# Last feed-forward down projection split into two token halves, with output transposes, evacuation and stores overlapped

A Trainium2 kernel in raw Bass, reviewed for correctness before it was run.

## The reference

~~~python
import jax, jax.numpy as jnp
from jax import lax
import numpy as np
D_MODEL = 1024
BATCH = 1
SEQ = 512
DEPTH = 2
GRID_W = 64
CTX_LEN = 256
N_MIXERS = 3
N_MOD = 9
D_FF = 2816
EPS = 1e-6
N_FOURIER_GROUPS = 4
D_CONV = D_MODEL
CONV_K = 31
N_HEADS = 16
HEAD_DIM = D_MODEL // N_HEADS
WIN_R = 8
WIN_C = 16
Q_BLOCK_C = 16
K_BAND_C = 32
N_COL_BLOCKS = GRID_W // Q_BLOCK_C
NEG_INF = -1e30
N_LAYERS_A = len(range(0, DEPTH, N_MIXERS))
N_LAYERS_B = len(range(1, DEPTH, N_MIXERS))
N_LAYERS_C = len(range(2, DEPTH, N_MIXERS))
kernel_name = "hybrid_fnet_conformer_natten_prefix_dit"
def rms_norm(x):
    xf = x.astype(jnp.float32)
    return (xf * lax.rsqrt(jnp.mean(xf * xf, axis=-1, keepdims=True) + EPS)).astype(x.dtype)
def head_rms_norm(t, gain):
    tf = t.astype(jnp.float32)
    return (tf * lax.rsqrt(jnp.mean(tf * tf, axis=-1, keepdims=True) + EPS)).astype(t.dtype) * gain
def modulate(h, shift, scale):
    return h * (1 + scale) + shift
def swiglu(h, w_in, w_out):
    g, u = jnp.split(h @ w_in, 2, axis=-1)
    return (jax.nn.silu(g) * u) @ w_out
def fourier_mix(h, w_out, b_out):
    b, l, d = h.shape
    hg = h.astype(jnp.float32).reshape(b, l, N_FOURIER_GROUPS, d // N_FOURIER_GROUPS)
    f = jnp.fft.fft2(hg, axes=(1, 3), norm="ortho").real
    return f.reshape(b, l, d).astype(h.dtype) @ w_out + b_out
def conformer_conv(h, w_in, b_in, w_dw, b_dw, ln_g, ln_b, w_out, b_out):
    a, g = jnp.split(h @ w_in + b_in, 2, axis=-1)
    u = a * jax.nn.sigmoid(g)
    u = lax.conv_general_dilated(
        u, w_dw[:, None, :], window_strides=(1,),
        padding=[(CONV_K // 2, CONV_K // 2)],
        dimension_numbers=("NWC", "WIO", "NWC"),
        feature_group_count=D_CONV) + b_dw
    uf = u.astype(jnp.float32)
    mu = jnp.mean(uf, axis=-1, keepdims=True)
    var = jnp.mean(jnp.square(uf - mu), axis=-1, keepdims=True)
    u = ((uf - mu) * lax.rsqrt(var + EPS)).astype(u.dtype) * ln_g + ln_b
    return jax.nn.silu(u) @ w_out + b_out
def neighbourhood_attention(a, ac, w_qkv, q_gain, k_gain, rpb, w_o, ctx_out):
    b, l, d = a.shape
    rows = l // GRID_W
    kr = min(WIN_R, rows)
    n_lat = kr * K_BAND_C
    scale = HEAD_DIM ** -0.5
    H, hd, ncb, qbc, kbc = N_HEADS, HEAD_DIM, N_COL_BLOCKS, Q_BLOCK_C, K_BAND_C
    q, k, v = jnp.split(a @ w_qkv, 3, axis=-1)
    q = head_rms_norm(q.reshape(b, l, H, hd), q_gain)
    k = head_rms_norm(k.reshape(b, l, H, hd), k_gain)
    v = v.reshape(b, l, H, hd)
    qc_, kc, vc = jnp.split(ac @ w_qkv, 3, axis=-1)
    n_ctx = ac.shape[1]
    kc = head_rms_norm(kc.reshape(b, n_ctx, H, hd), k_gain)
    vc = vc.reshape(b, n_ctx, H, hd)
    jb = np.arange(ncb)
    band0 = np.clip(jb * qbc - WIN_C // 2, 0, GRID_W - kbc)
    band_cols = band0[:, None] + np.arange(kbc)
    q_cols = jb[:, None] * qbc + np.arange(qbc)
    win0 = np.clip(q_cols - WIN_C // 2, 0, GRID_W - WIN_C)
    kcol = band_cols[:, None, None, :]
    w0 = win0[:, :, None, None]
    col_ok = np.broadcast_to((kcol >= w0) & (kcol < w0 + WIN_C), (ncb, qbc, kr, kbc)).reshape(ncb, qbc, n_lat)
    dc_idx = np.broadcast_to(np.clip(kcol - q_cols[:, :, None, None] + WIN_C - 1, 0, 2 * WIN_C - 2),
                             (ncb, qbc, kr, kbc))
    q_grid = q.reshape(b, rows, ncb, qbc, H, hd)
    k_grid = k.reshape(b, rows, GRID_W, H, hd)
    v_grid = v.reshape(b, rows, GRID_W, H, hd)
    def row_block(r):
        rs = jnp.clip(r - kr // 2, 0, rows - kr)
        q_r = lax.dynamic_index_in_dim(q_grid, r, axis=1, keepdims=False)
        def band(t):
            t = lax.dynamic_slice_in_dim(t, rs, kr, axis=1)[:, :, band_cols]
            return jnp.moveaxis(t, 2, 1).reshape(b, ncb, n_lat, H, hd)
        k_r, v_r = band(k_grid), band(v_grid)
        dr_idx = (rs - r + WIN_R - 1) + jnp.arange(kr)
        bias = rpb[:, dr_idx[None, None, :, None], dc_idx].reshape(H, ncb, qbc, n_lat).astype(jnp.float32)
        s_lat = jnp.einsum('bjqhd,bjnhd->bhjqn', q_r, k_r).astype(jnp.float32) * scale + bias
        s_lat = jnp.where(col_ok, s_lat, NEG_INF)
        s_ctx = jnp.einsum('bjqhd,bchd->bhjqc', q_r, kc).astype(jnp.float32) * scale
        p = jax.nn.softmax(jnp.concatenate([s_lat, s_ctx], axis=-1), axis=-1).astype(v.dtype)
        return (jnp.einsum('bhjqn,bjnhd->bjqhd', p[..., :n_lat], v_r)
                + jnp.einsum('bhjqc,bchd->bjqhd', p[..., n_lat:], vc))
    o = lax.map(row_block, jnp.arange(rows))
    y = jnp.moveaxis(o, 0, 1).reshape(b, l, d) @ w_o
    y_ctx = None
    if ctx_out:
        qc = head_rms_norm(qc_.reshape(b, n_ctx, H, hd), q_gain)
        s = jnp.einsum('bqhd,bkhd->bhqk', qc, kc).astype(jnp.float32) * scale
        pc = jax.nn.softmax(s, axis=-1).astype(vc.dtype)
        y_ctx = jnp.einsum('bhqk,bkhd->bqhd', pc, vc).reshape(b, n_ctx, d) @ w_o
    return y, y_ctx
def setup_inputs(seed: int = 0) -> dict:
    key = jax.random.key(seed)
    ks = jax.random.split(key, 24)
    D = D_MODEL
    def nrm(k, shape, s):
        return jax.random.normal(k, shape, jnp.float32) * s
    return {
        "x": nrm(ks[0], (BATCH, SEQ, D), 1.0),
        "c": nrm(ks[1], (BATCH, D), 1.0),
        "ctx": nrm(ks[2], (BATCH, CTX_LEN, D), 1.0),
        "c_ctx": nrm(ks[3], (D,), 1.0),
        "w_mod": nrm(ks[4], (DEPTH, D, N_MOD * D), 0.5 * D ** -0.5),
        "b_mod": nrm(ks[5], (DEPTH, N_MOD * D), 0.02),
        "w_ff_in": nrm(ks[6], (DEPTH, 2, D, 2 * D_FF), D ** -0.5),
        "w_ff_out": nrm(ks[7], (DEPTH, 2, D_FF, D), D_FF ** -0.5),
        "fnet_w_out": nrm(ks[8], (N_LAYERS_A, D, D), D ** -0.5),
        "fnet_b_out": nrm(ks[9], (N_LAYERS_A, D), 0.02),
        "conv_w_in": nrm(ks[10], (N_LAYERS_B, D, 2 * D_CONV), D ** -0.5),
        "conv_b_in": nrm(ks[11], (N_LAYERS_B, 2 * D_CONV), 0.02),
        "conv_w_dw": nrm(ks[12], (N_LAYERS_B, CONV_K, D_CONV), CONV_K ** -0.5),
        "conv_b_dw": nrm(ks[13], (N_LAYERS_B, D_CONV), 0.02),
        "conv_ln_g": 1.0 + nrm(ks[14], (N_LAYERS_B, D_CONV), 0.02),
        "conv_ln_b": nrm(ks[15], (N_LAYERS_B, D_CONV), 0.02),
        "conv_w_out": nrm(ks[16], (N_LAYERS_B, D_CONV, D), D_CONV ** -0.5),
        "conv_b_out": nrm(ks[17], (N_LAYERS_B, D), 0.02),
        "na_w_qkv": nrm(ks[18], (N_LAYERS_C, D, 3 * D), D ** -0.5),
        "na_q_gain": 1.0 + nrm(ks[19], (N_LAYERS_C, HEAD_DIM), 0.02),
        "na_k_gain": 1.0 + nrm(ks[20], (N_LAYERS_C, HEAD_DIM), 0.02),
        "na_rpb": nrm(ks[21], (N_LAYERS_C, N_HEADS, 2 * WIN_R - 1, 2 * WIN_C - 1), 0.1),
        "na_w_o": nrm(ks[22], (N_LAYERS_C, D, D), D ** -0.5),
    }
def reference(x, c, ctx, c_ctx, w_mod, b_mod, w_ff_in, w_ff_out, fnet_w_out, fnet_b_out,
              conv_w_in, conv_b_in, conv_w_dw, conv_b_dw, conv_ln_g, conv_ln_b, conv_w_out, conv_b_out,
              na_w_qkv, na_q_gain, na_k_gain, na_rpb, na_w_o):
    silu_c = jax.nn.silu(c)
    silu_cc = jax.nn.silu(c_ctx)
    h, hc = x, ctx
    for i in range(DEPTH):
        kind = i % N_MIXERS
        slot = i // N_MIXERS
        ctx_post = i < DEPTH - 1
        ctx_pre = ctx_post or kind == 2
        m = jnp.split((silu_c @ w_mod[i] + b_mod[i])[:, None, :], N_MOD, axis=-1)
        mc = jnp.split((silu_cc @ w_mod[i] + b_mod[i])[None, None, :], N_MOD, axis=-1)
        h = h + 0.5 * m[2] * swiglu(modulate(rms_norm(h), m[0], m[1]), w_ff_in[i, 0], w_ff_out[i, 0])
        if ctx_pre:
            hc = hc + 0.5 * mc[2] * swiglu(modulate(rms_norm(hc), mc[0], mc[1]), w_ff_in[i, 0], w_ff_out[i, 0])
        a = modulate(rms_norm(h), m[3], m[4])
        yc = None
        if kind == 0:
            y = fourier_mix(a, fnet_w_out[slot], fnet_b_out[slot])
            if ctx_post:
                yc = fourier_mix(modulate(rms_norm(hc), mc[3], mc[4]), fnet_w_out[slot], fnet_b_out[slot])
        elif kind == 1:
            cp = (conv_w_in[slot], conv_b_in[slot], conv_w_dw[slot], conv_b_dw[slot],
                  conv_ln_g[slot], conv_ln_b[slot], conv_w_out[slot], conv_b_out[slot])
            y = conformer_conv(a, *cp)
            if ctx_post:
                yc = conformer_conv(modulate(rms_norm(hc), mc[3], mc[4]), *cp)
        else:
            ac = modulate(rms_norm(hc), mc[3], mc[4])
            y, yc = neighbourhood_attention(a, ac, na_w_qkv[slot], na_q_gain[slot], na_k_gain[slot],
                                            na_rpb[slot], na_w_o[slot], ctx_post)
        h = h + m[5] * y
        if ctx_post:
            hc = hc + mc[5] * yc
        h = h + 0.5 * m[8] * swiglu(modulate(rms_norm(h), m[6], m[7]), w_ff_in[i, 1], w_ff_out[i, 1])
        if ctx_post:
            hc = hc + 0.5 * mc[8] * swiglu(modulate(rms_norm(hc), mc[6], mc[7]), w_ff_in[i, 1], w_ff_out[i, 1])
    return h
_drawn_inputs = setup_inputs
def setup_inputs(seed=0):
    import zlib
    import numpy as np
    out = dict(_drawn_inputs(seed))
    spreads = {}
    factors = {'fnet_b_out': 8.0,
     'conv_b_in': 8.0,
     'conv_b_dw': 8.0,
     'conv_ln_g': 8.0,
     'conv_ln_b': 8.0,
     'conv_b_out': 8.0}
    for name, (base, spread) in spreads.items():
        noise = np.random.default_rng([zlib.crc32(name.encode()), seed]).standard_normal(out[name].shape)
        drawn = base * np.exp(spread * noise) if base else spread * noise
        out[name] = __import__('jax').numpy.asarray(drawn.astype(out[name].dtype))
    for name, factor in factors.items():
        out[name] = (out[name] * factor).astype(out[name].dtype)
    return out
~~~

## The kernel before

This version passed the check below.

Parts that the change does not touch are left out, as marked.

~~~python
from contextlib import ExitStack
import numpy as np
import concourse.bass as bass
from concourse import mybir
F32 = mybir.dt.float32
F32R = mybir.dt.float32r
ALU = mybir.AluOpType
ACT = mybir.ActivationFunctionType
P = 128
EPS = 1e-6
N_GROUPS = 4
def hybrid_backbone(nc, x, c, w_mod, b_mod, w_ff_in, w_ff_out, fnet_w_out, fnet_b_out, conv_w_in,
                    conv_b_in, conv_w_dw, conv_b_dw, conv_ln_g, conv_ln_b, conv_w_out, conv_b_out,
                    dft_pair, dft_tail, out):
    T = x.shape[1]
    D = x.shape[2]
    KD = D // P
    TC = T // P
    FF = w_ff_out.shape[2]
    NI = FF // (2 * P)
    TAPS = conv_w_dw.shape[1]
    HALO = TAPS // 2
    NV = 9
    MU = 512
    UC = MU // P
    NMU = NV * D // MU
    GW = D // N_GROUPS
    assert T == 512 and D == 1024 and FF == NI * 2 * P and NI % 2 == 1 and GW == 2 * P
    HEAD = 4
    ROWS = 2 * NMU
    HEAD_ROW = ROWS - HEAD
    FNET_UNITS = (NMU - HEAD - 2 - (NI - 1)) + HEAD
    assert FNET_UNITS == N_GROUPS + 2
    FF_UNIT0 = [HEAD, NMU + HEAD, 2 * NMU - 2, None]
    NE = 6
    SIGMOID_EARLY = 3
    SPLIT = [(NE, 11)] * (KD - 2) + [(10, 9), (15, 6)]
    PE_TAPS = [list(range(e)) for e, _ in SPLIT]
    POOL_TAPS = [list(range(e, e + p)) for e, p in SPLIT]
    DVE_TAPS = [list(range(e + p, TAPS)) for e, p in SPLIT]
# ... lines 41 to 43 left out
    TERMS = 4
    FFA, FNET, FFB, FFC, CONV, FFD = range(6)
    FF_PHASE = [FFA, FFB, FFC, FFD]
# ... lines 47 to 50 left out
    UP, DOWN, DOWN_LAST, FIRST = {}, {}, {}, {}
    WO_UNITS = {}
    x_, y_, z_ = 0, 1, 2
    FIRST[FFA] = [place(x_), place(y_)]
    for ph, f in ((FFA, 0), (FNET, None), (FFB, 1), (FFC, 2), (CONV, None), (FFD, 3)):
# ... lines 56 to 64 left out
        elif ph == FNET:
            TABLE_TAIL = place(z_)
# ... lines 67 to 69 left out
        else:
            EXTRA_TAPS_BUF = z_
            CONV_UNITS = FIRST[ph] + [place((x_, y_, z_)[ch % 3]) for ch in range(2, KD)]
            WO_UNITS[ph] = [place(z_), place(x_), place(y_), place(z_)]
            FIRST[nxt] = [place(x_), place(y_)]
    PAIR = {FFA: 0, FNET: NI, FFB: NI + 3, FFC: 2 * NI + 3, CONV: 3 * NI + 3, FFD: 3 * NI + 9}
    TAIL = {FFA: 0, FNET: NI, FFB: NI + 1, FFC: 2 * NI + 1, FFD: 3 * NI + 1}
    HB = {"x": 0, FFA: KD}
    for prev, nxt, updates in ((FFA, FNET, NI), (FNET, FFB, 1), (FFB, FFC, NI), (FFC, CONV, NI), (CONV, FFD, 1)):
        HB[nxt] = HB[prev] + KD * updates
    NORM_H = [HB["x"], HB[FNET] - KD, HB[FNET], HB[FFC] - KD, HB[CONV] - KD, None, HB[CONV]]
    MOD_CALLS = [(0, 2, 0), (2, 4, HEAD), (4, NI + 3, HEAD + 2), (NI + 3, NMU + 2, NI + 5),
                 (NMU + 2, 2 * NMU - 4, NMU + HEAD), (2 * NMU - 4, 2 * NMU - 2, 2 * NMU - 2)]
    MOD_T_BANK = [0, 6, 0, 0, 0, 0]
    GATE_MOD = [3, 5, 6, 7]
    ADDS = KD - 1
    WO_ORDER = [4 * q + j + 2 * dd for q in range(2) for j in range(2) for dd in range(2)]
    IN_ORDER = list(range(KD))
    ctx = ExitStack()
    with ctx:
        def sb(name, shape, dt=F32):
            return ctx.enter_context(nc.sbuf_tensor(name, shape, dt))
        def sem(name):
            return ctx.enter_context(nc.semaphore(name))
        h = sb("h", [P, KD, T])
        a_hi = sb("a_hi", [P, KD, T], F32R)
        a_lo = sb("a_lo", [P, KD, T], F32R)
        p_hi = sb("p_hi", [P, 2, 2, T], F32R)
        p_lo = sb("p_lo", [P, 2, 2, T], F32R)
        w_hi = [sb(f"w_hi{b}", [P, 16, P], F32R) for b in range(3)]
        w_lo = [sb(f"w_lo{b}", [P, 16, P], F32R) for b in range(3)]
        raw_pair = [sb(f"raw_pair{s}", [P, 16, 2, P]) for s in range(2)]
        raw_down = sb("raw_down", [P, 16, P])
        raw_mod = sb("raw_mod", [P, 2, 4, MU])
# ... lines 104 to 150 left out
        C_COL, B_IN, B_DW, LN_G, LN_B, B_OUT, B_FNET = 0, 8, 24, 32, 40, 48, 56
        ps = [ctx.enter_context(nc.psum_tensor(f"bank{b}", [P, 512], F32)) for b in range(8)]
        TOK_BANK, RSTD_BANK, MEAN_BANK, MOD_BANK = 4, 5, 6, 7
        HEAD_BANK = {2: 2, 3: 3}
        SEQ_BANKS = [(4, 6)] * (N_GROUPS - 1) + [(1, 2)]
# ... lines 156 to 239 left out
        def _(sp):
# ... lines 241 to 328 left out
            converted(DOWN_LAST[0])
            sp.dma_start(raw_down[:].rearrange("p a n -> p (a n)"), dft_tail).then_inc(s_down_in, 16)
            converted(FIRST[FNET][0])
            converted(FIRST[FNET][1])
# ... lines 333 to 349 left out
            def conv_converted(ch):
                converted(CONV_UNITS[ch])
            for j in (2, 3):
                conv_converted(2 * j - 4)
                conv_converted(2 * j - 3)
                conv_pair(j, PAIR[CONV] + j)
            for q in range(2):
                conv_converted(2 * q + 4)
                conv_converted(2 * q + 5)
                wo_pair(conv_w_out, q, PAIR[CONV] + 4 + q)
            for q in range(2):
                converted(WO_UNITS[CONV][2 * q])
                converted(WO_UNITS[CONV][2 * q + 1])
                ff_pair(3, q, PAIR[FFD] + q)
            feed_forward(3, None)
            for half in range(2):
                for t in range(TC):
                    sp.wait_ge(s_out_row, half * TC + t + 1)
                    sp.dma_start(out[0, t * P:(t + 1) * P, half * 512:(half + 1) * 512],
                                 out_rows[0][:, t, half * 512:(half + 1) * 512]).then_inc(s_out, 16)
            sp.wait_ge(s_out, 16 * 2 * TC)
        @block.gpsimd
        def _(pool):
            pool.memset(ident[:], 0.0).then_inc(s_const, 1)
            pool.memset(ones[:], 1.0).then_inc(s_const, 1)
            pool.memset(mean_w[:], 1.0 / D).then_inc(s_const, 1)
            pool.memset(eps_col[:], EPS).then_inc(s_const, 1)
            pool.memset(u_pad[:], 0.0).then_inc(s_const, 1)
            pool.memset(ones_r[:].bitcast(F32), 1.0).then_inc(s_const, 1)
            pool.memset(mod_rows[:], 0.0).then_inc(s_const, 1)
            pool.wait_ge(s_const, 7)
            pool.affine_select(out=ident[:], in_=ident[:], compare_op=ALU.not_equal, fill=1.0, base=0,
                               pattern=[[-1, P]], channel_multiplier=1).then_inc(s_const, 1)
            adds = 0
            for ch in range(KD):
                acc = pool_acc[:, ch % 2]
                for j in range(len(POOL_TAPS[ch]) - 1):
                    term = before(ch, POOL_TAPS) + j + 1
                    pool.wait_ge(s_term, term + 1)
                    if j == 0:
                        if ch >= 2:
                            pool.wait_ge(s_tap, before(ch - 2, DVE_TAPS) + 2)
                        pool.tensor_tensor(acc, pool_term[:, (term - 1) % TERMS], pool_term[:, term % TERMS],
                                           ALU.add).then_inc(s_pool_tap, 1)
                    else:
                        pool.wait_ge(s_pool_tap, adds)
                        pool.tensor_tensor(acc, acc, pool_term[:, term % TERMS], ALU.add).then_inc(s_pool_tap, 1)
                    adds += 1
        @block.scalar
        def _(act):
            def pair_hi(unit, pair, j):
                b = unit[0]
                act.wait_ge(s_pair_in[pair % 2], 32 * (pair // 2 + 1))
                act.activation(w_hi[b][:], raw_pair[pair % 2][:, :, j, :], ACT.Copy).then_inc(s_w_hi[b], 1)
            def down_hi(b, loads):
                act.wait_ge(s_down_in, loads)
                act.activation(w_hi[b][:], raw_down[:], ACT.Copy).then_inc(s_w_hi[b], 1)
            def mod_hi(unit, sum_before=False):
                act.wait_ge(s_mod_mac, unit * 8 + 8)
                if sum_before:
                    act.wait_ge(s_mod_sum, unit)
                act.activation(mod_acc_hi[:], mod_acc[:], ACT.Copy).then_inc(s_mod_hi, 1)
            def squares(n, src, order, after=()):
                act.activation(table_dummy[:], eps_col[:], ACT.Sqrt)
                for o, d in enumerate(order):
                    if n == 5:
                        act.wait_ge(s_center, o + 1)
                    else:
                        act.wait_ge(s_h, NORM_H[n] + o + 1)
                    if o >= 2:
                        act.wait_ge(s_sq_sum, ADDS * n + max(o - 2, 1))
# ... lines 421 to 559 left out
            for ch in range(KD):
                act.wait_ge(s_u, ch + 1)
                if ch >= 2:
                    act.wait_ge(s_pe_tap, ch - 1)
                act.activation(u_hi[:, ch % 2], u_pad[:, ch % 3], ACT.Copy).then_inc(s_u_hi, 1)
                if ch + 2 < KD:
                    pair_hi(CONV_UNITS[ch + 2], PAIR[CONV] + (ch + 2) // 2, ch % 2)
# ... lines 567 to 582 left out
                    if j == products - 1 - (SIGMOID_EARLY if ch == KD - 2 else 0) and ch + 1 < KD:
                        sigmoid(ch + 1)
            units = WO_UNITS[CONV]
            for j in (1, 2, 0):
                if j == 0:
                    act.wait_ge(s_pe_tap, KD)
                pair_hi(units[j], PAIR[CONV] + 4 + j // 2, j % 2)
            squares(5, y_conv, IN_ORDER)
            modulated(5, ACT.Silu, vecs[:, LN_G:LN_G + KD], vecs[:, LN_B:LN_B + KD])
            act.wait_ge(s_take, HB[CONV] + 2)
            pair_hi(units[3], PAIR[CONV] + 5, 1)
            act.wait_ge(s_take, HB[CONV] + 4)
            pair_hi(FIRST[FFD][0], PAIR[FFD], 0)
            rms(6, WO_ORDER, 1, 6, [(5, lambda: pair_hi(FIRST[FFD][1], PAIR[FFD], 1))])
            feed_forward(3, None)
            for n in range(2 * TC):
                if n % 2:
                    act.wait_ge(s_out_t, n + 1)
                    act.wait_ge(s_out_row, n)
                    act.activation(out_rows[0][:, n % TC, (n // TC) * 512:(n // TC + 1) * 512],
                                   ps[n][:], ACT.Copy).then_inc(s_out_row, 1)
        @block.vector
        def _(dve):
            def pair_lo(unit, pair, j):
                b, use = unit
                dve.wait_ge(s_w_hi[b], use + 1)
                dve.tensor_tensor(w_lo[b][:], raw_pair[pair % 2][:, :, j, :], w_hi[b][:].bitcast(F32),
                                  ALU.subtract).then_inc(s_w[b], 1)
            def down_lo(unit):
                b, use = unit
                dve.wait_ge(s_w_hi[b], use + 1)
                dve.tensor_tensor(w_lo[b][:], raw_down[:], w_hi[b][:].bitcast(F32),
                                  ALU.subtract).then_inc(s_w[b], 1)
            def mod_mac(unit, half_ready, rows):
                for k in range(KD):
                    if k % 4 == 0:
                        half_ready(k // 4)
                    if k == 0:
                        if isinstance(unit, int) and unit > 0:
                            dve.wait_ge(s_mod_split, unit)
                        dve.tensor_scalar(mod_acc[:], rows(k), silu_c[:, 0:1], None,
                                          ALU.mult).then_inc(s_mod_mac, 1)
                    else:
                        dve.wait_ge(s_mod_mac, unit * 8 + k)
                        dve.scalar_tensor_tensor(out=mod_acc[:], in0=rows(k), scalar=silu_c[:, k:k + 1],
                                                 in1=mod_acc[:], op0=ALU.mult,
                                                 op1=ALU.add).then_inc(s_mod_mac, 1)
            def mod_lo(unit):
                dve.wait_ge(s_mod_hi, unit + 1)
                dve.tensor_tensor(mod_acc_lo[:], mod_acc[:], mod_acc_hi[:].bitcast(F32),
                                  ALU.subtract).then_inc(s_mod_split, 1)
            def mod_half_ready(loads):
                def ready(half):
                    dve.wait_ge(s_mod_in[half], loads)
                return ready
            def ring_rows(k):
                return raw_mod[:, k // 4, k % 4]
            def mod_row(unit):
# ... lines 641 to 643 left out
                dve.scalar_tensor_tensor(out=mod_rows[:], in0=ps[MOD_BANK][0:ROWS, :],
                                         scalar=ident[0:ROWS, bass.ds(unit, 1)], in1=mod_rows[:],
                                         op0=ALU.mult, op1=ALU.add).then_inc(s_mod_row, 1)
            def mod_columns(call):
                dve.wait_ge(s_mod_t, call + 1)
# ... lines 649 to 651 left out
            def row_range_columns(call, row0, row1, unit0):
# ... lines 653 to 655 left out
                src = ps[MOD_T_BANK[call]][:, 0:UC * ROWS].rearrange("p (c u) -> p c u", c=UC)[:, :, row0:row1]
                dve.tensor_tensor(cols[0], src, cols[1], ALU.add).then_inc(s_mod, 1)
            def ring_unit(unit):
                mod_mac(unit - 2, mod_half_ready(16 * (unit - HEAD + 1)), ring_rows)
                mod_lo(unit - 2)
            def square_add(n, o):
                if o == 0:
                    return
                dve.wait_ge(s_sq, KD * n + o + 1)
                if o == 1:
                    dve.tensor_tensor(sq_sum[:], tmp_a[:, 0], tmp_a[:, 1], ALU.add).then_inc(s_sq_sum, 1)
                else:
                    dve.wait_ge(s_sq_sum, ADDS * n + o - 1)
                    dve.tensor_tensor(sq_sum[:], sq_sum[:], tmp_a[:, o % 2], ALU.add).then_inc(s_sq_sum, 1)
            def token_rstd(n):
                dve.wait_ge(s_std, n + 1)
                dve.reciprocal(tok_rstd[:], tok_std[:]).then_inc(s_rstd, 1)
                dve.wait_ge(s_rstd, n + 1)
                for t in range(TC):
                    dve.tensor_scalar(diag[:, t], ident[:], tok_rstd[:, t:t + 1], None,
                                      ALU.mult).then_inc(s_diag, 1)
            def normed(n, src, after=()):
                def lo(k):
# ... lines 679 to 685 left out
                for k in range(KD):
                    if k >= 2:
                        dve.wait_ge(s_a_full, KD * n + k - 1)
                    dve.tensor_tensor(tmp_b[:, k % 2], src[:, k], ps[RSTD_BANK][:], ALU.mult).then_inc(s_t, 1)
                    if k >= 1:
                        lo(k - 1)
                lo(KD - 1)
            def gated(f, i, ch, par):
                dve.wait_ge(s_silu, i * 2 + (2 * NI * f + ch + 1))
                dve.tensor_tensor(tmp_b[:, ch], tmp_a[:, ch], ps[2 * ch + 1][:], ALU.mult).then_inc(s_prod, 1)
                dve.wait_ge(s_p_hi, i * 2 + (2 * NI * f + ch + 1))
                dve.tensor_tensor(p_lo[:, par, ch], tmp_b[:, ch], p_hi[:, par, ch].bitcast(F32),
                                  ALU.subtract).then_inc(s_p, 1)
            def flush(f, done, d):
                dve.wait_ge(s_take, done * KD + (HB[FF_PHASE[f]] + d + 1))
                dve.scalar_tensor_tensor(out=h[:, d], in0=ps[4 + d % 4][:], scalar=half_gate[:, f, d:d + 1],
                                         in1=h[:, d], op0=ALU.mult, op1=ALU.add).then_inc(s_h, 1)
            def next_lo(f, i, ch, par):
                b, use = UP[f][ch]
                pair_lo((b, i + (use + 1)), PAIR[FF_PHASE[f]] + par + 1, ch)
            def ff_step(f, i, par, unit, last_step, next_unit, after_down):
                down_lo((DOWN[f][0], i + (DOWN[f][1] - 1)))
                if after_down is not None:
                    after_down()
                if unit is not None:
                    mod_mac(unit, mod_half_ready(i * 16 + 16 * (FF_UNIT0[f] - HEAD + 2)), ring_rows)
                if unit is not None and after_down is not None:
                    mod_lo(unit)
                gated(f, i, 0, par)
                if last_step:
                    down_lo(DOWN_LAST[f])
                else:
                    next_lo(f, i, 0, par)
# ... lines 719 to 729 left out
            def feed_forward(f, n, next_unit):
# ... lines 731 to 742 left out
                def gate_columns():
                    if u0 is not None:
                        mod_row(u0 - 1)
                    if f == 0:
                        mod_columns(1)
                    la, v = f // 2, 2 if f % 2 == 0 else 8
                    dve.wait_ge(s_mod, GATE_MOD[f])
                    dve.tensor_scalar(half_gate[:, f], mod[:, la, v * KD:(v + 1) * KD], 0.5, None,
                                      ALU.mult).then_inc(s_gate, 1)
                    dve.wait_ge(s_gate, f + 1)
                def step(i, par, last_step, after_down=None):
                    ff_step(f, i, par, i + (u0 - 1) if f < 2 else None, last_step, next_unit, after_down)
                step(1, 1, False, gate_columns)
                with dve.Fori(0, (NI - 3) // 2) as r:
                    for odd in range(2):
                        step(r * 2 + (2 + odd), odd, False)
                step(NI - 1, 0, True)
                for d in range(KD):
                    flush(f, NI - 1, d)
                    if d >= 1 and n is not None:
                        square_add(n, d - 1)
                if n is not None:
                    square_add(n, KD - 1)
            def project(n, layer, after, unit=None):
                for o, d in enumerate(WO_ORDER):
                    dve.wait_ge(s_take, NORM_H[n] + o + 1)
                    dve.scalar_tensor_tensor(out=h[:, d], in0=ps[o % 4][:],
                                             scalar=mod[:, layer, 5 * KD + d:5 * KD + d + 1], in1=h[:, d],
                                             op0=ALU.mult, op1=ALU.add).then_inc(s_h, 1)
                    if o >= 1:
                        square_add(n, o - 1)
                    for at, work in after:
                        if at == o:
                            work()
                    if unit is not None and o in (1, 3, 5):
                        m = unit - 4 + o // 2
                        mod_row(m)
                        mod_lo(m + 1)
# ... lines 781 to 785 left out
            def add_mixer_bias(layer, col):
                dve.wait_ge(s_mod, (4, 6)[layer])
                dve.tensor_tensor(mix_bias[:, layer], mod[:, layer, 5 * KD:6 * KD], vecs[:, col:col + KD],
                                  ALU.mult).then_inc(s_bias, 1)
                dve.wait_ge(s_bias, (KD + 1) * layer + 1)
                for d in range(KD):
                    dve.tensor_scalar(h[:, d], h[:, d], mix_bias[:, layer, d:d + 1], None,
                                      ALU.add).then_inc(s_bias, 1)
                dve.wait_ge(s_bias, (KD + 1) * (layer + 1))
            for d in range(KD):
                dve.wait_ge(s_take, d + 1)
                dve.tensor_copy(h[:, d], ps[d % 4][:]).then_inc(s_h, 1)
                if d >= 1:
                    square_add(0, d - 1)
            square_add(0, KD - 1)
            def head_mac(unit):
                def ready(half):
                    dve.wait_ge(s_head_in[2 * unit + half], 16)
                mod_mac(unit, ready, lambda k: head_rows[unit][:, k])
            def head_row(unit):
# ... lines 806 to 810 left out
                dve.scalar_tensor_tensor(out=mod_rows[:], in0=ps[HEAD_BANK[unit]][0:ROWS, :],
                                         scalar=ident[0:ROWS, HEAD_ROW + unit:HEAD_ROW + unit + 1],
                                         in1=mod_rows[:], op0=ALU.mult, op1=ALU.add).then_inc(s_head_row, 1)
            dve.wait_ge(s_silu_c, 1)
            dve.wait_ge(s_const, 8)
# ... lines 816 to 827 left out
            V = NV * KD
# ... lines 829 to 889 left out
            for ch in range(KD + 1):
# ... lines 891 to 910 left out
                for j, tap in enumerate(DVE_TAPS[c1]):
                    src, w = u_pad[:, c1 % 3, tap:tap + T], wdw[:, c1, tap:tap + 1]
                    if j == 0 and apart:
                        dve.tensor_scalar(even, src, w, None, ALU.mult).then_inc(s_tap, 1)
                        continue
                    acc = dst = even if j % 2 == 0 else odd
# ... lines 917 to 925 left out
                    dve.scalar_tensor_tensor(out=dst, in0=src, scalar=w, in1=acc, op0=ALU.mult,
                                             op1=ALU.add).then_inc(s_tap, 1)
                dve.wait_ge(s_tap, taps + n_taps)
                if apart:
                    dve.tensor_tensor(y_conv[:, c1], y_conv[:, c1], even, ALU.add).then_inc(s_merge, 1)
                    dve.wait_ge(s_merge, c1 + 1)
                    dve.wait_ge(s_pe_tap, c1 + 1)
                dve.tensor_tensor(y_conv[:, c1], y_conv[:, c1], bank, ALU.add).then_inc(s_merge, 1)
                if c1 >= 1:
                    dve.wait_ge(s_merge, c1 + 1 + apart)
                    if c1 >= 2:
                        dve.wait_ge(s_y_sum, c1 - 1)
                    dve.tensor_tensor(sq_sum[:], y_conv[:, 0] if c1 == 1 else sq_sum[:], y_conv[:, c1],
                                      ALU.add).then_inc(s_y_sum, 1)
            units = WO_UNITS[CONV]
            pair_lo(units[0], PAIR[CONV] + 4, 0)
            dve.wait_ge(s_mean, 1)
            for d in range(KD):
                dve.tensor_tensor(y_conv[:, d], y_conv[:, d], ps[MEAN_BANK][:],
                                  ALU.subtract).then_inc(s_center, 1)
                if d >= 1:
                    square_add(5, d - 1)
            square_add(5, KD - 1)
            token_rstd(5)
            normed(5, y_conv, [(3, lambda: pair_lo(units[1], PAIR[CONV] + 4, 1)),
                               (5, lambda: pair_lo(units[2], PAIR[CONV] + 5, 0))])
            project(6, 1, [(2, lambda: pair_lo(units[3], PAIR[CONV] + 5, 1)),
                           (5, lambda: pair_lo(FIRST[FFD][0], PAIR[FFD], 0))])
            pair_lo(FIRST[FFD][1], PAIR[FFD], 1)
            token_rstd(6)
            normed(6, h)
            feed_forward(3, None, None)
            for n in range(2 * TC):
                if n % 2 == 0:
                    dve.wait_ge(s_out_t, n + 1)
                    if n:
                        dve.wait_ge(s_out_row, n)
                    dve.tensor_copy(out_rows[0][:, n % TC, (n // TC) * 512:(n // TC + 1) * 512],
                                    ps[n][:]).then_inc(s_out_row, 1)
        @block.tensor
        def _(pe):
            def product(bank, wh, wl, xh, xl, start, stop):
                pe.matmul(bank, wh, xh, start=start, stop=False, skip_group_check=True)
                pe.matmul(bank, wl, xh, start=False, stop=False, skip_group_check=True)
                return pe.matmul(bank, wh, xl, start=False, stop=stop, skip_group_check=True)
            def mod_sum(unit):
                pe.wait_ge(s_mod_split, unit + 1)
                pe.matmul(ps[MOD_BANK][0:ROWS, :], ones_r[:], mod_acc_hi[:], start=True, stop=False,
                          skip_group_check=True)
                pe.matmul(ps[MOD_BANK][0:ROWS, :], ones_r[:], mod_acc_lo[:], start=False, stop=True,
                          skip_group_check=True).then_inc(s_mod_sum, 1)
            def mod_transpose(call):
                pe.wait_ge(s_mod_row, MOD_CALLS[call][1])
                bank = ps[MOD_T_BANK[call]]
                for j in range(UC):
                    ins = pe.transpose(bank[:, j * ROWS:(j + 1) * ROWS], mod_rows[:, j * P:(j + 1) * P],
                                       ident[0:ROWS, 0:ROWS])
                ins.then_inc(s_mod_t, 1)
            def head_sum(unit):
                for half in range(2):
                    pe.wait_ge(s_head_in[2 * unit + half], 16)
                    for k in range(4 * half, 4 * half + 4):
                        ins = pe.matmul(ps[HEAD_BANK[unit]][0:ROWS, :], silu_c[:, k:k + 1].to_broadcast([P, ROWS]),
                                        head_rows[unit][:, k], start=k == 0, stop=k == KD - 1)
                ins.then_inc(s_head_sum, 1)
            def token_sums(n):
                pe.wait_ge(s_sq_sum, ADDS * (n + 1))
                for t in range(TC):
                    ins = pe.matmul(ps[TOK_BANK][:, t:t + 1], sq_sum[:, t * P:(t + 1) * P], ones[:, 0:1],
                                    start=True, stop=True, skip_group_check=True)
                ins.then_inc(s_tok, 1)
            def spread_rstd(n):
                for t in range(TC):
                    pe.wait_ge(s_diag, TC * n + t + 1)
                    ins = pe.matmul(ps[RSTD_BANK][:, t * P:(t + 1) * P], ones[:], diag[:, t], start=True,
                                    stop=True, skip_group_check=True)
                ins.then_inc(s_rb, 1)
            def in_chunk(b, banks, n, waits_a, done):
                for k in range(KD):
# ... lines 1005 to 1014 left out
                    for s in range(2):
                        ins = pe.matmul(ps[banks + s][:], w_hi[b][:, s * KD + k], a_lo[:, k], start=False,
                                        stop=k == KD - 1, skip_group_check=True)
                ins.then_inc(done, 1)
            def up(f, i, ch, n, waits_a):
                b, use = UP[f][ch]
                pe.wait_ge(s_w[b], i + (use + 1))
                if not (isinstance(i, int) and i == 0):
                    pe.wait_ge(s_prod, i * 2 + (2 * NI * f + ch - 1))
                in_chunk(b, 2 * ch, n, waits_a, s_gu)
            def down(f, done, par, unit, last=False):
                b = DOWN_LAST[f][0] if last else DOWN[f][0]
                pe.wait_ge(s_w[b], DOWN_LAST[f][1] + 1 if last else done + (DOWN[f][1] + 1))
                pe.wait_ge(s_p, done * 2 + (2 * NI * f + 2))
                for d in range(KD):
                    if d >= 4:
                        pe.wait_ge(s_h, done * KD + (HB[FF_PHASE[f]] + d - 3))
                    else:
                        pe.wait_ge(s_h, done * KD + (HB[FF_PHASE[f]] + d - 3))
                    if d == 3 and unit is not None:
                        pe.wait_ge(s_mod_row, unit + 1)
                    for j in range(2):
                        ins = product(ps[4 + d % 4][:], w_hi[b][:, j * KD + d], w_lo[b][:, j * KD + d],
                                      p_hi[:, par, j], p_lo[:, par, j], j == 0, j == 1)
                    ins.then_inc(s_take, 1)
            def feed_forward(f, n):
                u0 = FF_UNIT0[f]
# ... lines 1042 to 1046 left out
                def step(i, par, late_unit=False):
# ... lines 1048 to 1053 left out
                    up(f, i, 1, n, False)
                    unit = None
                    if late_unit:
                        pe.wait_ge(s_mod_row, u0)
                    if f < 2:
                        unit = i + (u0 - 1)
                        if not late_unit:
                            pe.wait_ge(s_h, i * KD + (HB[FF_PHASE[f]] - KD))
                        mod_sum(unit)
                    down(f, i - 1, 1 - par, unit)
                step(1, 1, late_unit=u0 is not None)
                with pe.Fori(0, (NI - 3) // 2) as r:
                    for odd in range(2):
                        step(r * 2 + (2 + odd), odd)
                step(NI - 1, 0)
                down(f, NI - 1, 0, None, last=True)
                if f < 3:
                    mod_transpose(2 if f == 0 else 3 + f)
            def project(layer, uses, order_waits, n, unit=None):
                o = 0
                for j, (b, use) in enumerate(uses):
                    pe.wait_ge(s_w[b], use + 1)
                    for dd in range(2):
                        if o >= 4:
                            pe.wait_ge(s_h, NORM_H[n] + o - 3)
                        for k in range(KD):
                            if o == 0:
                                pe.wait_ge(*order_waits(k))
                            ins = product(ps[o % 4][:], w_hi[b][:, dd * KD + k], w_lo[b][:, dd * KD + k],
                                          a_hi[:, k], a_lo[:, k], k == 0, k == KD - 1)
                        ins.then_inc(s_take, 1)
                        o += 1
                    if unit is not None:
# ... lines 1087 to 1090 left out
            pe.transpose(ps[MOD_BANK][:, C_COL:C_COL + KD], vec_rows[C_COL:C_COL + KD],
                         ident[0:KD, 0:KD]).then_inc(s_c_t, 1)
            pe.wait_ge(s_x_in, 16 * TC)
            for d in range(KD):
                if d >= 4:
                    pe.wait_ge(s_h, d - 3)
                for t in range(TC):
                    ins = pe.transpose(ps[d % 4][:, t * P:(t + 1) * P], x_rows[:, t, d * P:(d + 1) * P], ident[:])
                ins.then_inc(s_take, 1)
            pe.wait_ge(s_silu_c, 1)
            pe.wait_ge(s_h, KD)
            head_sum(2)
            mod_sum(0)
# ... lines 1104 to 1106 left out
            V = NV * KD
            for la in range(2):
                pe.transpose(ps[6][:, 64 + la * V:64 + (la + 1) * V], bmod_rows[:, la], ident[0:V, 0:V])
            for k in range(KD):
                ins = pe.transpose(ps[6][:, 256 + 32 * k:256 + 32 * k + TAPS], wdw_rows[:, k],
                                   ident[0:TAPS, 0:TAPS])
            ins.then_inc(s_vec_t, 1)
            spread_rstd(0)
            head_sum(3)
# ... lines 1116 to 1124 left out
            b_chan, b_seq = FIRST[FNET][0][0], (FIRST[FNET][1][0], TABLE_TAIL[0])
            pe.wait_ge(s_w[b_chan], FIRST[FNET][0][1] + 1)
            th = [w[b_chan][:].rearrange("p (z k a) n -> p z k (a n)", z=2, k=2)[:, 0] for w in (w_hi, w_lo)]
            def channel_dft(g):
# ... lines 1129 to 1139 left out
            def sequence_dft(g):
# ... lines 1141 to 1144 left out
                for t in range(TC):
                    if g == 0 and t % 2 == 0:
                        b, use = (FIRST[FNET][1], TABLE_TAIL)[t // 2]
                        pe.wait_ge(s_w[b], use + 1)
                    pe.wait_ge(s_y, TC * g + t + 1)
                    tabs = [w[b_seq[t // 2]][:].rearrange("p (t s a) n -> p t s (a n)", t=2, s=2)[:, t % 2]
                            for w in (w_hi, w_lo)]
                    for cc in range(2):
                        for s in range(2):
                            ch = slice(s * GW + cc * P, s * GW + (cc + 1) * P)
                            ins = product(ps[SEQ_BANKS[g][cc]][:], y_hi[:, t, ch], y_lo[:, t, ch], tabs[0][:, s],
                                          tabs[1][:, s], t == 0 and s == 0, t == TC - 1 and s == 1)
                    ins.then_inc(s_seq, 1)
            channel_dft(0)
            for g in range(N_GROUPS):
# ... lines 1160 to 1166 left out
            project(0, WO_UNITS[FNET], lambda k: (s_f, k + 1), 2, unit)
            pe.wait_ge(s_h, HB[FNET] + 5)
            mod_transpose(3)
            token_sums(2)
# ... lines 1171 to 1177 left out
            def conv_taps(ch):
# ... lines 1179 to 1182 left out
                for j, tap in enumerate(PE_TAPS[ch]):
                    pe.wait_ge(s_diag_tap, before(ch, PE_TAPS) + j + 1)
                    tap_hi, tap_lo = tap_matrix(ch, j)
                    ins = product(ps[4 + ch % 2][:], tap_hi, tap_lo,
                                  u_hi[:, ch % 2, tap:tap + T], u_lo[:, ch % 2, tap:tap + T],
                                  j == 0, j == n - 1)
                ins.then_inc(s_pe_tap, 1)
            for ch in range(KD):
                b, use = CONV_UNITS[ch]
                pe.wait_ge(s_w[b], use + 1)
                if ch >= 2:
                    pe.wait_ge(s_u, ch - 1)
                in_chunk(b, 2 * (ch % 2), 4, ch == 0, s_cgu)
                if ch >= 1:
                    conv_taps(ch - 1)
            conv_taps(KD - 1)
            pe.wait_ge(s_y_sum, KD - 1)
            pe.matmul(ps[MEAN_BANK][:], mean_w[:], sq_sum[:], start=True, stop=True).then_inc(s_mean, 1)
            token_sums(5)
            spread_rstd(5)
            project(1, WO_UNITS[CONV], lambda k: (s_a, KD * 5 + k + 1), 6)
            token_sums(6)
            spread_rstd(6)
            feed_forward(3, 6)
            for n in range(2 * TC):
                if n == 0:
                    pe.wait_ge(s_h, HB[FFD] + KD * NI)
                for j in range(4):
                    d = (n // TC) * 4 + j
                    ins = pe.transpose(ps[n][:, j * P:(j + 1) * P], h[:, d, (n % TC) * P:(n % TC + 1) * P], ident[:])
                ins.then_inc(s_out_t, 1)
def dft_tables(T, D):
    gw = D // N_GROUPS
    kc = np.arange(gw)
    ang = 2 * np.pi * ((kc[:, None] * kc[None, :]) % gw) / gw
    chan = np.concatenate([np.cos(ang), np.sin(ang)], axis=1) / np.sqrt(gw)
    ks = np.arange(T)
    ang = 2 * np.pi * ((ks[:, None] * ks[None, :]) % T) / T
    seq = np.concatenate([np.cos(ang), -np.sin(ang)], axis=1) / np.sqrt(T)
    unit0 = np.zeros((P, 16, P))
    unit0[:, :8] = chan.reshape(2, P, 4, P).transpose(1, 0, 2, 3).reshape(P, 8, P)
    rows = seq.reshape(T // P, P, 2 * T).transpose(1, 0, 2)
    unit1 = rows[:, :2].reshape(P, 16, P)
    pair = np.stack([unit0, unit1], axis=2).reshape(P, -1)
    tail = rows[:, 2:].reshape(P, -1)
    return pair.astype(np.float32), tail.astype(np.float32)
_INS = ["x", "c", "w_mod", "b_mod", "w_ff_in", "w_ff_out", "fnet_w_out", "fnet_b_out", "conv_w_in", "conv_b_in",
        "conv_w_dw", "conv_b_dw", "conv_ln_g", "conv_ln_b", "conv_w_out", "conv_b_out"]
def kernel(**inputs):
# ... lines 1232 to 1235 left out
    def give(name, a):
        arrays[name] = a
        args.append(nc.dram_tensor(name, a.shape, mybir.dt.from_np(a.dtype), kind="ExternalInput").ap())
# ... lines 1239 to 1244 left out
    args.append(nc.dram_tensor("out_h", shape, F32, kind="ExternalOutput").ap())
# ... lines 1246 to 1249 left out
~~~

## The change

The change shortens the kernel's tail. The last down projection of the fourth feed-forward runs as two passes over 256 tokens each, so the first half of `h` is final while the second half is still being multiplied. Output transposes for tokens 0 to 255 go between the two parts of the second pass and rotate through PSUM banks 0 to 3. ScalarE takes most of the evacuations while VectorE is still flushing, and the stores follow the new order in `OUT_ORDER`.

~~~diff
--- before.py
+++ after.py
@@ -84,8 +84,13 @@
     GATE_MOD = [3, 5, 6, 7]
     ADDS = KD - 1
     WO_ORDER = [4 * q + j + 2 * dd for q in range(2) for j in range(2) for dd in range(2)]
     IN_ORDER = list(range(KD))
+    HT = T // 2
+    HALF = [slice(0, HT), slice(HT, T)]
+    LAST = HB[FFD] + KD * (NI - 1)
+    OUT_ORDER = [(2 * hf + t, half) for hf in range(2) for half in range(2) for t in range(2)]
+    OUT_BY_ACT = [0, 1, 2, 3, 5, 7]
     ctx = ExitStack()
     with ctx:
         def sb(name, shape, dt=F32):
             return ctx.enter_context(nc.sbuf_tensor(name, shape, dt))
@@ -361,13 +366,12 @@
                 converted(WO_UNITS[CONV][2 * q])
                 converted(WO_UNITS[CONV][2 * q + 1])
                 ff_pair(3, q, PAIR[FFD] + q)
             feed_forward(3, None)
-            for half in range(2):
-                for t in range(TC):
-                    sp.wait_ge(s_out_row, half * TC + t + 1)
-                    sp.dma_start(out[0, t * P:(t + 1) * P, half * 512:(half + 1) * 512],
-                                 out_rows[0][:, t, half * 512:(half + 1) * 512]).then_inc(s_out, 16)
+            for n, (t, half) in enumerate(OUT_ORDER):
+                sp.wait_ge(s_out_row, n + 1)
+                sp.dma_start(out[0, t * P:(t + 1) * P, half * 512:(half + 1) * 512],
+                             out_rows[0][:, t, half * 512:(half + 1) * 512]).then_inc(s_out, 16)
             sp.wait_ge(s_out, 16 * 2 * TC)
         @block.gpsimd
         def _(pool):
             pool.memset(ident[:], 0.0).then_inc(s_const, 1)
@@ -594,14 +598,15 @@
             act.wait_ge(s_take, HB[CONV] + 4)
             pair_hi(FIRST[FFD][0], PAIR[FFD], 0)
             rms(6, WO_ORDER, 1, 6, [(5, lambda: pair_hi(FIRST[FFD][1], PAIR[FFD], 1))])
             feed_forward(3, None)
-            for n in range(2 * TC):
-                if n % 2:
+            for n, (t, half) in enumerate(OUT_ORDER):
+                if n in OUT_BY_ACT:
                     act.wait_ge(s_out_t, n + 1)
-                    act.wait_ge(s_out_row, n)
-                    act.activation(out_rows[0][:, n % TC, (n // TC) * 512:(n // TC + 1) * 512],
-                                   ps[n][:], ACT.Copy).then_inc(s_out_row, 1)
+                    if n:
+                        act.wait_ge(s_out_row, n)
+                    act.activation(out_rows[0][:, t, half * 512:(half + 1) * 512],
+                                   ps[n % 4][:], ACT.Copy).then_inc(s_out_row, 1)
         @block.vector
         def _(dve):
             def pair_lo(unit, pair, j):
                 b, use = unit
@@ -699,8 +704,13 @@
             def flush(f, done, d):
                 dve.wait_ge(s_take, done * KD + (HB[FF_PHASE[f]] + d + 1))
                 dve.scalar_tensor_tensor(out=h[:, d], in0=ps[4 + d % 4][:], scalar=half_gate[:, f, d:d + 1],
                                          in1=h[:, d], op0=ALU.mult, op1=ALU.add).then_inc(s_h, 1)
+            def flush_half(f, hf, d):
+                hs = HALF[hf]
+                dve.wait_ge(s_take, LAST + KD * hf + d + 1)
+                dve.scalar_tensor_tensor(out=h[:, d, hs], in0=ps[4 + d % 4][:, hs], scalar=half_gate[:, f, d:d + 1],
+                                         in1=h[:, d, hs], op0=ALU.mult, op1=ALU.add).then_inc(s_h, 1)
             def next_lo(f, i, ch, par):
                 b, use = UP[f][ch]
                 pair_lo((b, i + (use + 1)), PAIR[FF_PHASE[f]] + par + 1, ch)
             def ff_step(f, i, par, unit, last_step, next_unit, after_down):
@@ -756,14 +766,18 @@
                 with dve.Fori(0, (NI - 3) // 2) as r:
                     for odd in range(2):
                         step(r * 2 + (2 + odd), odd, False)
                 step(NI - 1, 0, True)
+                if n is None:
+                    for hf in range(2):
+                        for d in range(KD):
+                            flush_half(f, hf, d)
+                    return
                 for d in range(KD):
                     flush(f, NI - 1, d)
-                    if d >= 1 and n is not None:
+                    if d >= 1:
                         square_add(n, d - 1)
-                if n is not None:
-                    square_add(n, KD - 1)
+                square_add(n, KD - 1)
             def project(n, layer, after, unit=None):
                 for o, d in enumerate(WO_ORDER):
                     dve.wait_ge(s_take, NORM_H[n] + o + 1)
                     dve.scalar_tensor_tensor(out=h[:, d], in0=ps[o % 4][:],
@@ -954,15 +968,14 @@
             pair_lo(FIRST[FFD][1], PAIR[FFD], 1)
             token_rstd(6)
             normed(6, h)
             feed_forward(3, None, None)
-            for n in range(2 * TC):
-                if n % 2 == 0:
+            for n, (t, half) in enumerate(OUT_ORDER):
+                if n not in OUT_BY_ACT:
                     dve.wait_ge(s_out_t, n + 1)
-                    if n:
-                        dve.wait_ge(s_out_row, n)
-                    dve.tensor_copy(out_rows[0][:, n % TC, (n // TC) * 512:(n // TC + 1) * 512],
-                                    ps[n][:]).then_inc(s_out_row, 1)
+                    dve.wait_ge(s_out_row, n)
+                    dve.tensor_copy(out_rows[0][:, t, half * 512:(half + 1) * 512],
+                                    ps[n % 4][:]).then_inc(s_out_row, 1)
         @block.tensor
         def _(pe):
             def product(bank, wh, wl, xh, xl, start, stop):
                 pe.matmul(bank, wh, xh, start=start, stop=False, skip_group_check=True)
@@ -1065,8 +1078,10 @@
                 with pe.Fori(0, (NI - 3) // 2) as r:
                     for odd in range(2):
                         step(r * 2 + (2 + odd), odd)
                 step(NI - 1, 0)
+                if f == 3:
+                    return
                 down(f, NI - 1, 0, None, last=True)
                 if f < 3:
                     mod_transpose(2 if f == 0 else 3 + f)
             def project(layer, uses, order_waits, n, unit=None):
@@ -1203,15 +1218,33 @@
             project(1, WO_UNITS[CONV], lambda k: (s_a, KD * 5 + k + 1), 6)
             token_sums(6)
             spread_rstd(6)
             feed_forward(3, 6)
-            for n in range(2 * TC):
-                if n == 0:
-                    pe.wait_ge(s_h, HB[FFD] + KD * NI)
+            def last_down(hf, ds):
+                hs, b = HALF[hf], DOWN_LAST[3][0]
+                for d in ds:
+                    pe.wait_ge(s_h, LAST + KD * hf + d - 3)
+                    for j in range(2):
+                        ins = product(ps[4 + d % 4][:, hs], w_hi[b][:, j * KD + d], w_lo[b][:, j * KD + d],
+                                      p_hi[:, 0, j, hs], p_lo[:, 0, j, hs], j == 0, j == 1)
+                    ins.then_inc(s_take, 1)
+            def out_transpose(n):
+                t, half = OUT_ORDER[n]
+                pe.wait_ge(s_h, LAST + KD * (n // 4) + 4 * half + 4)
+                if n >= 4:
+                    pe.wait_ge(s_out_row, n - 3)
                 for j in range(4):
-                    d = (n // TC) * 4 + j
-                    ins = pe.transpose(ps[n][:, j * P:(j + 1) * P], h[:, d, (n % TC) * P:(n % TC + 1) * P], ident[:])
+                    ins = pe.transpose(ps[n % 4][:, j * P:(j + 1) * P], h[:, 4 * half + j, t * P:(t + 1) * P], ident[:])
                 ins.then_inc(s_out_t, 1)
+            pe.wait_ge(s_w[DOWN_LAST[3][0]], DOWN_LAST[3][1] + 1)
+            pe.wait_ge(s_p, 2 * NI * 4)
+            last_down(0, range(KD))
+            last_down(1, range(4))
+            for n in range(4):
+                out_transpose(n)
+            last_down(1, range(4, KD))
+            for n in range(4, 8):
+                out_transpose(n)
 def dft_tables(T, D):
     gw = D // N_GROUPS
     kc = np.arange(gw)
     ang = 2 * np.pi * ((kc[:, None] * kc[None, :]) % gw) / gw
~~~

## The check

The check is the build for the chip, then a run in the instruction-level simulator with its race detector on. The run must end, and the outputs must be finite and agree with the reference within bounds. The ways it can end:

A. it passes
B. a data race: two accesses to the same memory (SBUF, PSUM or DRAM) that nothing orders, a PSUM bank conflict among them
C. a semaphore race: a wait that different increments can meet, or an increment or clear that is not ordered with a wait and can change what the wait sees
D. deadlock or hang: instructions wait on each other for ever, whether the build finds the cycle, the simulator stops, or the run times out
E. NaN or inf turns up in an output or on the way
F. wrong values: finite, but they differ from the reference by more than the check allows
G. a read of memory that was never written or still holds another tile's data, or an access out of bounds
H. the build refuses the kernel: no space, an operand or instruction that the hardware rules do not allow, or a check of the builder such as low-precision accumulation
I. the chip stops the program with an error

## The review, before the run

**Base counts.** NI = 11 and KD = 8, so HB[FFD] = 288 and `LAST` = 368. Both `s_take` and `s_h` stand at 368 once round 9 is multiplied and flushed. The tail now adds 16 to each instead of 8, and nothing later uses the old total.

**Banks 4–7, PE against DVE.** `last_down` waits for `LAST + KD * hf + d - 3`.
- hf=0, d<4 needs the round 9 flush of d+4, which brings `s_h` to 368-8+d+5 = 365+d. This matches.
- hf=0, d≥4 needs flush (0,d-4), which gives 368+d-3. This matches.
- hf=1, d<4 needs flush (0,d+4), which gives 368+d+5. This matches.
- hf=1, d≥4 needs flush (1,d-4), which gives 376+d-3. This matches.

`flush_half` waits for `LAST + KD * hf + d + 1`, exactly the increment of its own product.

**Written bits.** The second pass starts with `start=True` on columns 256–511 and clears the whole bank's bits. Columns 0–255 were already flushed and are not read again. Each group covers one column range and closes at j==1.

**Operands of the last down.**
- The par index 0 equals the removed call `down(f, NI - 1, 0, None, last=True)`.
- `s_p >= 2 * NI * 4` is 88, the same as 20+66+2.
- The wait on `s_w[DOWN_LAST[3][0]]` is unchanged.
- The 256-column slices of `p_hi` and `p_lo` match the output slice.

**Banks 0–3.** The last up products used them. `s_p` = 88 comes after the ScalarE silu read and the VectorE `gated` read, so transposes 0–3 may overwrite them. Transpose n≥4 reuses bank n-4 and waits for `s_out_row >= n - 3`, reached only when evacuation n-4 is complete.

**h.** `out_transpose` waits for 368+4 and 368+8 for the first half, then 376+4 and 376+8 for the second. These are the flushes of d 0–3 and d 4–7. While PE reads columns 0–255, VectorE writes only columns 256–511, so the bytes are disjoint. VectorE's own read of `h` after its round 9 write is ordered through `s_h`, PE and `s_take`.

**Evacuation chain.** ScalarE takes 0,1,2,3,5,7 and VectorE takes 4 and 6. Every one after n=0 waits for `s_out_row >= n`, so the increments are totally ordered and no wait can be met by the wrong one. SP waits for n+1 in the same order. The final 16·8 matches eight stores.

**Deadlock.** PE runs pass 0, d 0–3 of pass 1, transposes 0–3, d 4–7, then transposes 4–7. VectorE completes all 16 flushes before evacuation 4, and no flush depends on an evacuation. ScalarE evacuates 0–3 without VectorE's evacuations. Transpose 4 needs only `s_h` = 380 and `s_out_row` = 1. No cycle exists.

**Indices.** `OUT_ORDER` gives (0,0),(1,0),(0,1),(1,1),(2,0),(3,0),(2,1),(3,1), so each token block and half appears once. Transpose, copy and store use the same t and half. The early returns affect only f=3 on PE and the `n is None` call on VectorE. Products and copies stay in the same formats, so the numerics are unchanged.

**Least trusted place.** The storage behind `out_rows[0]` is not shown. ScalarE now writes it while the last products still read `w_hi`, `w_lo`, `p_hi` and `p_lo`, which the old order excluded. The view spans 4×1024 fp32, or 16 KiB per partition. A single weight buffer or product buffer is 8 KiB, so it cannot hold the view. 16 KiB buffers such as `raw_pair`, `raw_mod`, `a_hi` or `a_lo` have had their last use before `s_p` = 88 or before the first half flushes. Evacuation 0 comes after both through `s_out_t`.

A 90%, B 4%, C 1%, D 1%, E 0.5%, F 1.5%, G 0.5%, H 1%, I 0.5%.

Forecast: A

## The result

The version passed the check. It also gave the right result on a Trainium2 chip.

## An earlier try

An earlier version of this change failed with a data race:

~~~text
PsumBankConflict: PSUM bank conflict (core 0): DVE READ(bank4) and the earlier PE WRITE(bank4) both use PSUM bank 4, partitions 0-31, and nothing orders them: the earlier instruction is PE instruction #7785 and engine DVE is only synchronized with PE instructions through #7766. Two engines may not access one 2048-byte PSUM bank within the same 32-partition quadrant at the same time, reads included and whether or not their bytes overlap (here partitions 0-127 on PE and 0-127 on DVE): the bank is one single-ported RAM per partition and the hardware does not arbitrate. On trn2 the NEFF runs to completion and NRT reports TRAINIUM_NC_ERROR_TYPE_PSUM_COLLISION (NRT_EXEC_COMPLETED_WITH_ERR, code 1004), a colliding read can return corrupted data and a colliding Activation or DVE write is mostly dropped; measured for every pairing of a PE write, an Activation read or write and a DVE read or write in one block, clean across quadrants and across banks. Order the two with a semaphore wait, or put them on different banks. (neuron-cc's scheduler fences such pairs, in a pass concourse does not run; Tile serializes the accesses to each PSUM bank.)
[cut]
~~~

From that version to this one:

~~~diff
--- before.py
+++ after.py
@@ -1216,19 +1216,19 @@
             token_sums(5)
             spread_rstd(5)
             project(1, WO_UNITS[CONV], lambda k: (s_a, KD * 5 + k + 1), 6)
             token_sums(6)
             spread_rstd(6)
             feed_forward(3, 6)
             def last_down(hf, ds):
                 hs, b = HALF[hf], DOWN_LAST[3][0]
                 for d in ds:
-                    pe.wait_ge(s_h, LAST + KD * (hf if d >= 4 else 0) + d - 3)
+                    pe.wait_ge(s_h, LAST + KD * hf + d - 3)
                     for j in range(2):
                         ins = product(ps[4 + d % 4][:, hs], w_hi[b][:, j * KD + d], w_lo[b][:, j * KD + d],
                                       p_hi[:, 0, j, hs], p_lo[:, 0, j, hs], j == 0, j == 1)
                     ins.then_inc(s_take, 1)
             def out_transpose(n):
                 t, half = OUT_ORDER[n]
                 pe.wait_ge(s_h, LAST + KD * (n // 4) + 4 * half + 4)
                 if n >= 4:
                     pe.wait_ge(s_out_row, n - 3)
~~~

## Which parts matter

Each of these was run through the same check:

- the change without its part at lines 365 to 369 (from `for half in range(2):`) of the kernel before: failed with a data race ("RaceCondition: Single-core race (core 0) / WRITE(raw_pair0) without proper synchronization with prior op READ(raw_pair0) that updates out_stored to 48, but this WRITE only waited on out_stored >= 0. The prior op is SDMA packets on HWDGE queue of SP (qSPDynamicHW) engines 0,1,2,3,4,5,6,7,8,9,10,11,12,13,14,15 (#228 on engine 0). / Prior Instruction I-598 :  SP DMACopy wait:S[out_rows_ready]>=3 out=[dt.float32@out_h_set+262144:[[1024, 128], [1, 512]]] in=[dt.float32@raw_pair0_set+2048:[[4096, 128], [1, 512]]] queue=qSPDynamicHW mode=Copy oob_is_err=True cc")
- the change without its part at lines 1069 to 1214 (from `down(f, NI - 1, 0, None, last=True)`) of the kernel before: deadlocked ("DeadlockException: Deadlock detected! / simulate(): machine quiescent with 14 timeline(s) still parked — deadlock: /   core 0 I-2256: parked on SemWait { wait: SyncWait { sync_type: semaphore, id: 179, ant_name: Some("out_rows_ready"), wait_mode: sem_ge_imm, wait_value: Some(5), wait_reg: None }, receive_overhead_ns: 8 }")

## Why

**Banks 4–7 between the two passes.** This is the riskiest place, because the earlier try failed here. VectorE reads columns 0–255 of a bank in `flush_half`, and PE then writes columns 256–511 of the same bank. The bytes are disjoint, but the tool forbids the overlap "whether or not their bytes overlap". The Trainium skill's PSUM page likewise says to guard by bank and quadrant, not by address.

`LAST` is 288 + 8·10 = 368. For pass 1, d=0, PE reuses bank 4, which flush (0,4) must have left. That flush raises `s_h` to 373.
- The passing line, `pe.wait_ge(s_h, LAST + KD * hf + d - 3)`, gives 373.
- The earlier line, `LAST + KD * (hf if d >= 4 else 0) + d - 3`, gave 365. Pass 0 had already waited for 372 at d=7, so this wait held nothing back.

The tool's numbers fit. Flush (0,4) waits for the product of d=4. If matmuls alone are numbered, d=5, 6 and 7 add 3·6 = 18, and the first matmul of pass 1 is 19 after it: 7766 + 19 = 7785. The numbering rule itself is not shown.

**Written bits.** `j == 0` restarts the bank on each pass and clears bits over the whole bank. Pass 0's group in that bank has closed and been flushed by then. Alternating the halves j by j inside one d, each with its own start, would lose a partial sum (not run).

**Banks 0–3.** Transpose n≥4 writes the bank of evacuation n-4. `pe.wait_ge(s_out_row, n - 3)` is met only once that evacuation has finished. A wait of `n - 4` would let PE write during the read (not run).

**`h` before the transposes.** Transposes 0–3 need 372 or 376, and pass 1, d=3 has already waited for 376. Transposes 4 and 5 need 380, which pass 1, d=7 has waited for. Only the wait for 384 adds anything: transpose 6 makes it and transpose 7 repeats it. While PE reads columns 0–255, VectorE writes only 256–511 of this SBUF buffer.

**Store order.** Each store's wait must fit its block's place in `OUT_ORDER`. With the old SP loop, the third store was t=2, half 0, after `s_out_row` ≥ 3. The new order evacuates that block at n=4. The tool shows this store: output offset 262144 = 2·128·1024, source `raw_pair0` + 2048, `out_stored` to 48. Evacuation 4 then writes what that store reads, with nothing between them: a race, and the store is early as well.

The same message settles where `out_rows[0]` lives: in `raw_pair0`. That buffer's last weight pair in this phase is 42 + 10 = 52. VectorE's `pair_lo` read of it precedes the `s_w` wait of PE's last up products, and `s_out_t` carries that order to evacuation 0.

**PE's part against VectorE's part.** Without the PE tail, `down` raises `s_take` eight times, to 376, and PE goes on to its transposes. In VectorE's code all 16 half flushes come before evacuation 4. Flush (1,0) waits for 377, which nothing will supply. ScalarE evacuates 0–3 and leaves `s_out_row` at 4. SP's store n=4 and ScalarE's evacuation 5 both then wait for 5, the value in the tool's message, which does not name the engine. The increment they need is VectorE's evacuation 4, which stands behind the stuck flush.

**Not settled.** The runs do not test each wait inside the PE part alone, and nothing printed shows how much time the change saves. VectorE's parked wait is worked out from the code, not printed.

## On a chip

The version also gave the right result on a Trainium2 chip, as the result states; how many runs or inputs that covers is not shown. A simulator pass alone would leave open whether engine timing on silicon exposes an unordered pair the detector failed to model, and the tool text says a bank collision ends in status 1004 with possibly corrupted reads.

## The review in hindsight

The forecast was right. The deciding step was the table for banks 4–7, above all "hf=1, d<4 needs flush (0,d+4), which gives 368+d+5." That is the exact case the earlier try had wrong: its wait gave 365+d there. The review kept the disjoint-bytes argument for `h` in SBUF and judged the PSUM banks by bank.

The index check, "Transpose, copy and store use the same t and half", covers what the run with the old store loop broke. The deadlock paragraph put VectorE's 16 flushes before evacuation 4, the order on which the run without the PE part stuck.

The place named least trusted, the storage behind `out_rows[0]`, was reasoned by size, with `raw_pair` among the candidates. The race message of the run with the old store loop later named `raw_pair0`, so that argument held.

One thing went unsaid: most of the `out_transpose` waits on `s_h` are already implied by `last_down`. Only the wait for 384, made at transpose 6 and repeated at 7, adds an order. This did not affect the forecast.

## What to carry to other kernels

When one pass over a set of PSUM banks is split into two, recompute every reuse wait at the seam: the first tiles of the second pass must wait for the last flushes of the first pass, even though they touch other columns. Check that each wait value is the count which the needed flush reaches; a value not above what the engine has already waited for adds no order, so an earlier wait must already cover that flush. When a production order changes, change each consumer's order with it, and match the number of increments on one engine to the waits on the other, or the tail can race or stop.
